# A change to a kernel

A Trainium2 kernel in raw Bass. Each change is traced through the code before it is run; then its result is given, and at the end why.

## The inputs

From the reference program:

~~~python
D_MODEL = 1024
BATCH = 1
SEQ = 128
DEPTH = 2
DEC_BATCH = 1
DEC_SEQ = 256
PAST_LEN = 128
GRID_W = 64
N_MIXERS = 2
N_LAYERS_A = (DEPTH + 1) // 2
N_LAYERS_B = DEPTH // 2
HD_A = 64
H_A = D_MODEL // (2 * HD_A)
H_B = 16
HD_B = D_MODEL // H_B
NA_KH = 8
NA_KW = 16
ROPE_BASE = 10000.0
N_GROUPS = 4
EXP_PER_GROUP = 8
N_EXPERTS = N_GROUPS * EXP_PER_GROUP
TOP_K = 2
D_EXPERT = 512
MOE_BLOCK = 128
Q_BLOCK = 128
LN_EPS = 1e-5
DEEPNORM_ALPHA = (2.0 * DEPTH) ** 0.25
DEEPNORM_BETA = (8.0 * DEPTH) ** -0.25
kernel_name = 'hybrid_diffattn_natten_hmoe_prefix_step'
_drawn_inputs = setup_inputs
def setup_inputs(seed: int = 0) -> dict:
    key = jax.random.key(seed)
    ks = jax.random.split(key, 26)
    f32 = jnp.float32
    D = D_MODEL
    def nrm(k, shape, scale):
        return jax.random.normal(k, shape, f32) * scale
    return {
        'x_prompt': nrm(ks[0], (BATCH, SEQ, D), 1.0),
        'x_sample': nrm(ks[1], (DEC_BATCH, DEC_SEQ, D), 1.0),
        'cache_a_k': nrm(ks[2], (DEC_BATCH, N_LAYERS_A, PAST_LEN, 2 * H_A, HD_A), 1.0),
        'cache_a_v': nrm(ks[3], (DEC_BATCH, N_LAYERS_A, PAST_LEN, H_A, 2 * HD_A), 1.0),
        'cache_b_k': nrm(ks[4], (DEC_BATCH, N_LAYERS_B, PAST_LEN, H_B, HD_B), 1.0),
        'cache_b_v': nrm(ks[5], (DEC_BATCH, N_LAYERS_B, PAST_LEN, H_B, HD_B), 1.0),
        'c': nrm(ks[6], (DEC_BATCH, D), 1.0),
        'c_ctx': nrm(ks[7], (D,), 1.0),
        'w_ada': nrm(ks[8], (DEPTH, D, 6 * D), 0.5 * D ** -0.5),
        'b_ada': nrm(ks[9], (DEPTH, 6 * D), 0.02),
        'ln_g': 1.0 + nrm(ks[10], (DEPTH, 2, D), 0.02),
        'ln_b': nrm(ks[11], (DEPTH, 2, D), 0.02),
        'w_qkv_a': nrm(ks[12], (N_LAYERS_A, D, 3 * D), D ** -0.5),
        'lam_a': nrm(ks[13], (N_LAYERS_A, 4, HD_A), 0.1),
        'subln_a': 1.0 + nrm(ks[14], (N_LAYERS_A, 2 * HD_A), 0.02),
        'w_o_a': nrm(ks[15], (N_LAYERS_A, D, D), DEEPNORM_BETA * D ** -0.5),
        'w_qkv_b': nrm(ks[16], (N_LAYERS_B, D, 3 * D), D ** -0.5),
        'rpb_b': nrm(ks[17], (N_LAYERS_B, H_B, 2 * NA_KH - 1, 2 * NA_KW - 1), 0.02),
        'w_o_b': nrm(ks[18], (N_LAYERS_B, D, D), DEEPNORM_BETA * D ** -0.5),
        'w_rg': nrm(ks[19], (DEPTH, D, N_GROUPS), D ** -0.5),
        'b_rg': nrm(ks[20], (DEPTH, N_GROUPS), 0.01),
        'w_re': nrm(ks[21], (DEPTH, D, N_EXPERTS), D ** -0.5),
        'b_re': nrm(ks[22], (DEPTH, N_EXPERTS), 0.01),
        'w_gate': nrm(ks[23], (DEPTH, N_EXPERTS, D, D_EXPERT), D ** -0.5),
        'w_up': nrm(ks[24], (DEPTH, N_EXPERTS, D, D_EXPERT), D ** -0.5),
        'w_down': nrm(ks[25], (DEPTH, N_EXPERTS, D_EXPERT, D), DEEPNORM_BETA * D_EXPERT ** -0.5),
    }
def setup_inputs(seed=0):
    import zlib
    import numpy as np
    out = dict(_drawn_inputs(seed))
    spreads = {}
    factors = {'cache_b_k': 6.238,
     'cache_b_v': 5.197,
     'lam_a': 8.0,
     'subln_a': 31.501,
     'rpb_b': 200.0,
     'b_rg': 54.463,
     'b_re': 64.0}
    for name, (base, spread) in spreads.items():
        noise = np.random.default_rng([zlib.crc32(name.encode()), seed]).standard_normal(out[name].shape)
        drawn = base * np.exp(spread * noise) if base else spread * noise
        out[name] = jnp.asarray(drawn.astype(out[name].dtype))
    for name, factor in factors.items():
        out[name] = (out[name] * factor).astype(out[name].dtype)
    return out
~~~

## The kernel

This version passes the check below. Parts that the changes do not touch are left out, as marked.

~~~python
from contextlib import ExitStack
import math
import numpy as np
import concourse.bass as bass
from concourse import mybir
P = 128
D = 1024
KD = D // P
NT = 3
LAYERS = 2
HEADS = 16
HD = 64
# ... lines 13 to 20 left out
G = 4
BLK = P // G
FW = DE // G
W = 2 * FW
WD = D // G
NB = (NT * P * TOPK + NE * (BLK - 1)) // BLK
NBX = NB + 2
RING = 6
BASE = (RING, 0, 2 * RING)
# ... lines 30 to 50 left out
NTHR = NT * P // BLK
N_CUM = NE + BUFS
C_ID, C_POS, C_TRI, C_ONE, C_IOTA, C_TOK, C_ROPE, C_WIN, C_BASE, C_LOW, C_THR, C_SPARE, C_SKIP, C_PIECE, C_SEL, C_PAR, C_ZERO = np.cumsum(
# ... lines 54 to 62 left out
def constants():
# ... lines 64 to 66 left out
    c[:, C_POS:C_POS + P] = p[None, :] % BLK
# ... lines 68 to 82 left out
    c[:, C_THR:C_THR + NTHR] = BLK * np.arange(NTHR)[None, :]
# ... lines 84 to 86 left out
    c[:, C_SPARE] = TOPK * NT * P + 1 + p % BLK
    c[:, C_SKIP] = 2.0 * NT * P * (p % BLK)
    c[:, C_PIECE] = p // BLK
    for j in range(G):
        c[j, C_SEL + j * BLK:C_SEL + j * BLK + 2] = 1.0
    return c
def backbone_kernel(nc, x_prompt, x_sample, cache_a_k, cache_a_v, cache_b_k, cache_b_v, c, c_ctx,
# ... lines 94 to 97 left out
    with ctx:
        def sb(name, shape, dt=F32):
            return ctx.enter_context(nc.sbuf_tensor(name, shape, dt))
# ... lines 101 to 103 left out
        def sem(name):
            return ctx.enter_context(nc.semaphore(name))
        def sem2(name):
            return [sem(f"{name}_{l}") for l in range(LAYERS)]
        cst = sb("cst", [P, C_ZERO])
        x = sb("x", [P, NT, D])
        modb = sb("modb", [P, 4, D])
        wr = sb("wr", [P, LAYERS, KD, NG + NE])
        br = sb("br", [P, LAYERS, NG + NE])
        condr = sb("condr", [P, 2, KD])
        cond = sb("cond", [P, KD, BLK])
        modT = sb("modT", [P, 2, 2, KD])
        lnc = sb("lnc", [P, 2, KD])
        nmr = sb("nmr", [P, NT])
        lamb = sb("lamb", [P, 4 * HD])
        lam = sb("lam", [P, 4])
        negm = sb("negm", [P, 2, 2])
        most = sb("most", [P, 4])
        sums = sb("sums", [P, 2, 2, PAIRS])
        sqs = sb("sqs", [P, 2, 4])
        hvar = sb("hvar", [P, 4])
        hrs = sb("hrs", [P, 2, 4])
        htmp = sb("htmp", [P, 4])
        hpol = sb("hpol", [P, 4])
        subc = sb("subc", [P, KD])
        rsum = sb("rsum", [P, 2 * HEADS])
        st = sb("st", [P, 4, 6])
        mv = sb("mv", [P, NT, 2])
        var = sb("var", [P, 8])
        newt = sb("newt", [P, 8])
        rstd = sb("rstd", [P, 8])
        gatew = sb("gatew", [P, 2, NT])
        sloti = sb("sloti", [P, 2 * NT], I32)
        tokf = sb("tokf", [P, NBX + 8])
        gatef = sb("gatef", [P, NBX + 8])
# ... lines 139 to 144 stand in the diff
        qkv, hT, qT, kT, kctx, vctx, o = overlay([
            ("qkv", [P, NT, 3 * D], F32), ("hT", [P, KD, NT * P], F32), ("qT", [P, KD, NT * P], F32),
            ("kT", [P, KD, 4 * P], F32), ("kctx", [P, D], F32), ("vctx", [P, D], F32), ("o", [P, NT, D], F32)])
        sb("large_region", [P, 2 * RING * CH])
        rope, t1 = overlay([("rope", [P, 4, 512], F32), ("t1", [P, D], F32)])
        (btab,) = overlay([("btab", [P, HEADS * BM * GRID_W], F32)])
        yo, xg, place, tokens, xs, gt, late, mst, mbias, sg, hp, hm = overlay([
            ("yo", [P, 2, WD], F32), ("xg", [P, LANES, WD], F32),
            ("place", [P, NT * P], F32), ("tokens", [P, NT * P], F32), ("xs", [P, KD, BLK], F32), ("gt", [P, 2, WD], F32),
            ("late", [P, 3136 - ((LANES + 4) * WD + KD * BLK + 2 * NT * P)], F32), ("mst", [P, 2, 512], F32),
            ("mbias", [G, 2, 512], F32), ("sg", [P, FW], F32), ("hp", [P, FW], F32), ("hm", [P, G, BLK], F32)])
        _, where = overlay([("where_gap", [P, 5184], F32), ("where", [P, 2 * NT * P], F32)])
        sb("small_region", [P, 6144])
        hTf = hT[:, :, :].rearrange("p k n -> p (k n)")
        prob = [hTf[:, 768 * i:768 * (i + 1)].rearrange("p (h n) -> p h n", h=2) for i in range(2)]
# ... lines 160 to 165 stand in the diff
        def tile_ps(t):
            return ps_t[:, 1024 * t:1024 * (t + 1)]
        def acc_at(j, t):
            return (j, t * WD) if t < 2 else (4 + j // 2, j % 2 * WD)
        def acc_tile(t):
            if t < 2:
                return ps[:, 0:G, t * WD:(t + 1) * WD]
            return ps[:, G:G + 2, :].rearrange("p b (j w) -> p (b j) w", w=WD)
        ident = cst[:, C_ID:C_ID + P]
        ones = cst[:, C_ONE:C_ONE + P]
        tri = cst[:, C_TRI:C_TRI + P]
        mdram = nc.dram_tensor("mdram", (LAYERS, 2, 6 * D), F32).ap()
        xmod = nc.dram_tensor("xmod", (NT * P, D), F32).ap()
        bpad = nc.dram_tensor("bpad", (2, HEADS * BM, BREP, P), F32).ap()
        ld_small = sem("ld_small")
        ld_x, ld_wr, cond_zero, lnc_ld = sem("ld_x"), sem("ld_wr"), sem("cond_zero"), sem("lnc_ld")
        st_land = [sem(f"st_land{i}") for i in range(RING)]
# ... lines 183 to 189 stand in the diff
        lam_rdy = sem("lam_rdy")
        pad_done, x2_done = sem("pad_done"), sem("x2_done")
        gt_ld, x2_added = sem("gt_ld"), sem("x2_added")
        bias_ld = sem("bias_ld")
        ld_cond = sem("ld_cond")
        out_done = sem("out_done")
# ... lines 196 to 199 left out
        roped = sem("roped")
        qk_ps, qT_ev, kT_ev = sem2("qk_ps"), sem2("qT_ev"), sem2("kT_ev")
        sc_done, negm_rdy, exp_done, comb_done = sem2("sc_done"), sem2("negm_rdy"), sem2("exp_done"), sem2("comb_done")
        pT_done, pT_ev, pv_done, o_ev, o_rdy = sem2("pT_done"), sem2("pT_ev"), sem2("pv_done"), sem2("o_ev"), sem2("o_rdy")
        oT_ps, oT_rdy = sem2("oT_ps"), sem2("oT_rdy")
        xm_rdy, xmod_w, xT_ps, xT_rdy = sem2("xm_rdy"), sem2("xmod_w"), sem2("xT_ps"), sem2("xT_rdy")
        rt_pe, rt_dve, rt_act = sem2("rt_pe"), sem2("rt_dve"), sem("rt_act")
        tab_rdy, tok_rdy, rt_free = sem("tab_rdy"), sem("tok_rdy"), sem("rt_free")
        lg_rdy, sel_rdy, key_rdy, key_ps = sem("lg_rdy"), sem("sel_rdy"), sem("key_rdy"), sem("key_ps")
        top_rdy, top_ps, x01_rdy = sem("top_rdy"), sem("top_ps"), sem("x01_rdy")
        moe_land = [[sem(f"moe_land{l}_{i}") for i in range(RING)] for l in range(LAYERS)]
        gu_used, dn_used = sem2("gu_used"), sem2("dn_used")
        idx_rdy = sem2("idx_rdy")
        gath = [[sem(f"gath{l}_{i}") for i in range(LANES)] for l in range(LAYERS)]
        xs_rdy, sg_rdy, hm_rdy = sem2("xs_rdy"), sem2("sg_rdy"), sem2("hm_rdy")
        yo_rdy, y_added, y_third = sem2("yo_rdy"), sem2("y_added"), sem2("y_third")
        pe_steps = sem("pe_steps")
        pool_steps, sp_steps = sem("pool_steps"), sem("sp_steps")
        sq_done, sq_rdy, hn_rdy = sem("sq_done"), sem("sq_rdy"), sem("hn_rdy")
        x_rdy, nmr_rdy = sem2("x_rdy"), sem("nmr_rdy")
        h_last, y_out = sem("h_last"), sem("y_out")
# ... lines 221 to 224 left out
        WO0.append(QKV_B + 12)
        MOE0 = [QKV_B, WO0[1] + WO_N]
        def qkv_chunk(l, c):
            return QKV_B + c if l else QKV_A + 3 * c + 2 * max(c - 8, 0)
        def ada_chunk(i, k):
# ... lines 230 to 244 stand in the diff
        UNITS = NT * PAIRS
        ADA_BANK = (6, 6, 7, 6, 7, 6)
        def wait_chunk(eng, n):
            eng.wait_ge(st_land[n % RING], 16 * (n // RING + 1))
        def table(eng, col, lo, hi):
            return eng.value_load(tabi[0:1, bass.ds(col, 1)] if not isinstance(col, int) else tabi[0:1, col:col + 1],
                                  min_val=lo, max_val=hi)
        def wait_apart(eng, step, s, value):
            eng.wait_ge(s, value)
            eng.sem_inc(step, 1)
        def taken(l, s, start):
            return (gu_used[l], start * 2 + (s // 2 + 1)) if s < GU else (dn_used[l], start * 2 + (s - GU + 1))
        def read_up(b):
            return b * 2 + 4
        block = ctx.enter_context(nc.Block())
        @block.sync
        def _(sp):
            def load_ada(i, k):
# ... lines 263 to 269 stand in the diff
                    .then_inc(st_land[n % RING], 16)
            for k in range(KD):
                load_ada(0, k)
            for l in range(LAYERS):
                wq = w_qkv[l].rearrange("a (k p) n -> p (a k) n", k=KD)
                for cidx in range(12):
                    n = qkv_chunk(l, cidx)
                    g, ck = cidx // 4, cidx % 4
                    sp.wait_ge(st_free, n + 1)
                    if l and cidx < RING:
                        wait_apart(sp, sp_steps, *taken(0, n % RING, n_all))
                    sp.dma_start(raw[:, n % RING, :].rearrange("p (k n) -> p k n", k=2),
                                 wq[:, 2 * ck:2 * ck + 2, g * D:(g + 1) * D]).then_inc(st_land[n % RING], 16)
# ... lines 283 to 289 left out
                for c in range(WO_N):
                    n = WO0[l] + c
                    sp.wait_ge(st_free, n + 1)
                    sp.dma_start(raw[:, n % RING, :].rearrange("p (k n) -> p k n", k=2),
                                 wo[:, 2 * c:2 * c + 2, :]).then_inc(st_land[n % RING], 16)
# ... lines 295 to 297 left out
                def load(i, e, base, freed):
                    landed = i * 16
                    for s in range(RING):
                        if freed is None:
                            last = MOE0[l] - 1 - (MOE0[l] - 1 - s) % RING if i == 1 else WO0[l] + WO_N - 1
                            sp.wait_ge(st_free, RING + last + 1)
# ... lines 304 to 331 left out
                with sp.Fori(BUFS, n_load) as i:
                    load(i, table(sp, T_LIST + i, 0, NE - 1), table(sp, T_BASE + i, 0, 2 * RING),
                         table(sp, T_FREE + i, 0, NB))
                landed = n_load * 16
                for s in range(RING):
                    wait_apart(sp, sp_steps, moe_land[l][s], landed)
                for s in range(RING):
                    sp.sem_inc(moe_land[l][s], 16 * (LEAST - 2))
# ... lines 340 to 345 left out
        def _(pool):
# ... lines 347 to 354 left out
            def rows(l, cnd, vec):
                return mdram[l, cnd:cnd + 1, vec * D:(vec + 1) * D].to_broadcast([P, D])
            def load_mod(l, stage):
                for cnd in range(2):
                    for i, vec in enumerate((3 * stage + 1, 3 * stage)):
                        pool.dma_start(modb[:, 2 * cnd + i, :], rows(l, cnd, vec)).then_inc(mod_ld, 16)
            def load_gates(l):
                for cnd in range(2):
                    pool.dma_start(lnb[:, cnd, :], rows(l, cnd, 2)).then_inc(lnb_ld, 16)
            def load_gate_pieces(l):
                for cnd in range(2):
                    for j in range(G):
                        pool.dma_start(gt[j * BLK:(j + 1) * BLK, cnd, :],
                                       mdram[l, cnd:cnd + 1, 5 * D + j * WD:5 * D + (j + 1) * WD].to_broadcast([BLK, WD]))\
# ... lines 369 to 372 left out
            def chain(ins):
                pool.drain()
                return ins
            for l in range(LAYERS):
                ck, cv = ((cache_a_k, cache_a_v), (cache_b_k, cache_b_v))[l]
                if l == 0:
                    pool.wait_ge(st_free, RING + KD)
                pool.dma_start(kctx[:, :], ck[0, 0].rearrange("t h d -> t (h d)")).then_inc(ctx_ld[l], 16)
# ... lines 381 to 390 left out
                            q0 = 64 * hf + 8 * qh
                            pool.dma_start(btab[q0:q0 + 8, :].rearrange("p (a n) -> p a n", n=GRID_W), src)                                .then_inc(bias_ld, 16)
                nk, nv = ((new_a_k, new_a_v), (new_b_k, new_b_v))[l]
                pool.wait_ge(qkv_ev[l], 6)
                pool.dma_start(nk[0, 0].rearrange("t h d -> t (h d)"), qkv[:, 0, D:2 * D]).then_inc(out_done, 16)
# ... lines 396 to 401 stand in the diff
                def head_norm(q):
                    t, half = q // 2, q % 2
                    s0, ss, r = sums[:, t % 2, 0, 4 * half:4 * half + 4], sqs[:, half, :], hrs[:, half, :]
                    pool.wait_ge(exp_done[l], 4 * q + 4)
                    chain(pool.tensor_scalar(hvar[:, :], s0, EPS, None, ALU.mult))
                    chain(pool.tensor_tensor(hvar[:, :], hvar[:, :], s0, ALU.mult))
                    pool.wait_ge(sq_rdy, q + 1)
                    if q >= 2:
                        pool.wait_ge(o_ev[l], q - 1)
# ... lines 411 to 423 left out
                    pool.sem_inc(hn_rdy, 1)
# ... lines 425 to 430 left out
                for t in range(NT):
                    pool.wait_ge(xm_rdy[l], t + 1)
                    pool.dma_start(xmod[t * P:(t + 1) * P, :], o[:, t, :]).then_inc(xmod_w[l], 16)
                    if t < NT - 1:
# ... lines 435 to 437 left out
                        pool.sem_inc(x01_rdy, 1)
                pool.wait_ge(mod_used, l + 1)
                load_gate_pieces(l)
                load_affine(l, 0, modb)
# ... lines 442 to 444 left out
                def gather(b, lane):
# ... lines 446 to 449 left out
                    pool.indirect_dma_start(out=xg[:, lane, :], out_offset=None,
                                            in_=xmod.rearrange("r (j w) -> (r j) w", j=G),
                                            in_offset=bass.IndirectOffsetOnAxis(ap=at, axis=0),
                                            bounds_check=G * NT * P - 1, oob_is_err=False)\
# ... lines 454 to 464 left out
                load_affine(l, 1, modb)
# ... lines 466 to 480 left out
        def _(act):
            small = 0
            def load(dst, src):
                nonlocal small
# ... lines 485 to 488 left out
            act.dma_start(cst[:, :], consts[:, 0:C_ZERO]).then_inc(ld_x, 16)
# ... lines 490 to 493 left out
            act.activation(cond[:, :, 0:2].rearrange("p k c -> p c k"), condr[:, :, :], ACT.Silu).then_inc(cond_rdy, 1)
# ... lines 495 to 497 left out
            def take_ada(i):
                act.wait_ge(st_free, RING + ada_chunk(i, KD - 1) + 1)
                if i == 2 or i == 5:
                    act.wait_ge(mt_ps, 1 + i // 5)
                if i > 2:
                    act.wait_ge(mblk_saved[i % 2], 32 * ((i - 1) // 2))
                act.activation(mst[:, i % 2, :], ps[:, ADA_BANK[i], :], ACT.Copy).then_inc(mblk_ev, 1)
                if i:
                    act.wait_ge(mblk_ev, i + 1)
                    lo = (i % 3) * CH
                    for c in range(2):
                        act.dma_start(mdram[i // 3, c, lo:lo + CH].rearrange("(j n) -> j n", j=G), mst[c:P:BLK, i % 2, :])\
                            .then_inc(mblk_saved[i % 2], 16)
                if i == 3:
                    for r, w in enumerate((ln_g, ln_b)):
                        act.dma_start(mst[2 + r:2 * BLK:BLK, 1, :], w[0, 1].rearrange("(j n) -> j n", j=2)).then_inc(lnc_ld, 16)
# ... lines 514 to 516 left out
            take_ada(0)
# ... lines 518 to 531 left out
            def take_transposed(dst, done, ready, tiles=range(NT)):
                for t in tiles:
# ... lines 534 to 536 left out
            for l in range(LAYERS):
# ... lines 538 to 540 left out
                        for k in range(KD // 2 if t else KD):
                            take_h(t, k).then_inc(hp_act, 1)
                for g in range(3):
                    for t in range(NT):
                        if t < NT - 1:
                            act.wait_ge(qkv_done[l], 2 * g + t + 1)
# ... lines 547 to 556 stand in the diff
                def exps(u):
                    t = u // PAIRS
                    n = keys[t]
                    e = prob[u % 2]
                    act.wait_ge(negm_rdy[l], u + 1)
                    if u >= 2:
# ... lines 563 to 597 left out
                if l == 0:
                    take_ada(5)
# ... lines 600 to 609 left out
                if l == 0:
                    act.wait_ge(nmr_rdy, 1)
                    for t in range(2):
                        act.activation(x[:, t, :].rearrange("p (j w) -> p j w", j=G), acc_tile(t), ACT.Identity,
                                       bias=nmr[:, t:t + 1], scale=rstd[:, t:t + 1])\
                            .then_inc(h_rdy[1], 1)
        @block.tensor
        def _(pe):
            mm = nc.tensor.matmul
            pe.sem_inc(st_free, RING)
            for l in range(LAYERS):
                pe.sem_inc(gu_used[l], 2)
                pe.sem_inc(dn_used[l], 2)
# ... lines 623 to 635 stand in the diff
                             raw[:, n % RING, j * 512:(j + 1) * 512], start=(k == 0), stop=(k == KD - 1))
                ins.then_inc(st_free, 1)
            def by_stride(a, k):
                return a.rearrange("p (c k) -> p k c", k=KD)[:, k, :]
            def by_run(a, k):
                return a[:, k * P:(k + 1) * P]
            def transpose_tiles(src, ready, done, rows=by_stride, tiles=range(NT), least=NT):
                for t in tiles:
                    pe.wait_ge(ready, min(t + 1, least))
                    for k in range(KD):
                        ins = nc.tensor.transpose(tile_ps(t)[:, k * P:(k + 1) * P], rows(src(t), k), ident)
                    ins.then_inc(done, 1)
            def project(lhs, nk, k0, slot, last, tile_done):
                for kk in range(nk):
                    k = k0 + kk
                    for t in range(NT):
                        for hf in range(2):
                            ins = mm(ps[:, 2 * t + hf, :], lhs[:, k, t * P:(t + 1) * P],
                                     raw[:, slot, kk * D + hf * 512:kk * D + (hf + 1) * 512],
# ... lines 655 to 657 left out
                ins.then_inc(st_free, 1)
            for k in range(KD):
# ... lines 660 to 664 left out
                ada_wave(0, k)
# ... lines 666 to 669 left out
            pe.wait_ge(mblk_ev, 1)
            turn_mod(0, 7)
            for l in range(LAYERS):
# ... lines 673 to 675 left out
                else:
                    pe.wait_ge(mblk_ev, 6)
# ... lines 678 to 683 left out
                for g in range(3):
                    if g:
                        pe.wait_ge(qkv_ev[l], 3 * g)
                    for ck in range(4):
                        n = qkv_chunk(l, 4 * g + ck)
# ... lines 689 to 696 stand in the diff
                    pe.wait_ge(roped, 4)
                    pe.wait_ge(mblk_ev, 5)
                pe.wait_ge(qkv_ev[l], 9)
                pe.wait_ge(ctx_ld[l], 32)
                for j in range(PAIRS):
# ... lines 702 to 720 left out
                def scores(u):
# ... lines 722 to 724 left out
                    for h in range(2):
                        ins = mm(ps[:, 2 * (u % 2) + h, 0:keys[t]],
# ... lines 727 to 739 left out
                def attend(u):
# ... lines 741 to 744 left out
                    if l == 0:
                        if u % 4 == 0 and u >= 8:
                            pe.wait_ge(o_ev[l], u // 4 - 1)
                        for i in range(nk):
                            ins = mm(tile_ps(3)[:, lo:lo + P], probT[u % 2][:, 0, i * P:(i + 1) * P], values(t, i, lo, lo + P),
                                     start=(i == 0), stop=(i == nk - 1))
                    else:
                        if u >= 2:
                            pe.wait_ge(o_ev[l], u - 1)
                        for i in range(nk):
                            for h in range(2):
                                ins = mm(ps[HD * h:HD * (h + 1), 6 + u % 2, 0:P], values(t, i, lo + HD * h, lo + HD * (h + 1)),
# ... lines 757 to 763 left out
                        scores(u + 3)
                    if u:
                        attend(u - 1)
                attend(UNITS - 1)
                if l == 0:
                    pe.wait_ge(mblk_ev, 4)
                    pe.wait_ge(lnc_ld, 32)
                    turn_mod(1, 4)
                if l == 0:
                    transpose_tiles(lambda t: o[:, t, :], o_rdy[l], oT_ps[l])
                    pe.wait_ge(oT_rdy[l], NT)
                else:
                    pe.wait_ge(o_ev[l], UNITS)
                def wo_tile(t):
                    for c in range(WO_N):
                        if t == NT - 1 and c == WO_N // 2:
                            logits(0).then_inc(lg_rdy, 1)
                        n = WO0[l] + c
                        if t == 0:
                            wait_chunk(pe, n)
                        for kk in range(2):
                            k = 2 * c + kk
                            for hf in range(2):
                                ins = mm(ps[:, 2 * t + hf, :], oT[:, k, t * P:(t + 1) * P],
                                         raw[:, n % RING, kk * D + hf * 512:kk * D + (hf + 1) * 512],
                                         start=(k == 0), stop=(k == KD - 1))
                        if t == NT - 1:
                            ins.then_inc(st_free, 1)
# ... lines 792 to 803 left out
                def logits(t):
                    pe.wait_ge(xT_rdy[l], t + 1)
                    for k in range(KD):
                        if t == NT - 1 and k == KD // 2:
                            pe.wait_ge(xT_rdy[l], NT + 1)
                        ins = mm(ps[:, 2 * t, 0:w36], qT[:, k, t * P:(t + 1) * P], wr[:, l, k, :],
                                 start=(k == 0), stop=(k == KD - 1))
                    return ins
                def waves(lo, hi):
                    if l == 0:
                        for a in range(lo, hi):
                            ada_wave(5, a)
                wo_tile(0)
                waves(0, 2)
                wo_tile(1)
                turn_x(0)
                if l == 0:
                    pe.wait_ge(ld_wr, 16 * LAYERS * 4)
                wo_tile(2)
                turn_x(1)
                logits(1)
                pe.wait_ge(top_rdy, l + 1)
                mm(ps[0:1, 7, P:P + NE], ones[:, 0:1], rt[:, 384:384 + NE], start=True, stop=True).then_inc(top_ps, 1)
                waves(2, 4)
                turn_x(2)
                logits(2).then_inc(rt_pe[l], 1)
                waves(4, 8)
                pe.wait_ge(rt_dve[l], 1)
                a_all = rt[:, 384:480].rearrange("p (t e) -> p t e", t=NT)
                for t in range(NT):
                    mm(ps[0:NE, 5, 0:1], a_all[:, t, :], ones[:, 0:1], start=(t == 0), stop=(t == NT - 1))
                for t in range(NT):
                    ins = mm(ps[0:1, 5, 64:64 + NE], ones[:, 0:1], a_all[:, t, :], start=(t == 0), stop=(t == NT - 1))
                ins.then_inc(rt_pe[l], 1)
                def running(t):
                    for i in range(t + 1):
                        mm(ps[:, 7, t * NE:(t + 1) * NE], tri if i == t else ones, a_all[:, i, :],
# ... lines 841 to 844 left out
                mm(ps[0:NE, 3, P:P + NE], ones[0:1, 0:NE], rt[0:1, 1400:1400 + NE], start=True, stop=True)
                mm(ps[0:NE, 3, P + NE:P + NE + 1], rt[0:1, 1400:1400 + NE], ones[0:1, 0:1], start=True, stop=True)\
# ... lines 847 to 849 left out
                mm(ps[0:NE, 4, 0:2], rt[0:NE, 1440:1440 + NE], rt[0:NE, 600:602], start=True, stop=True)
                if l == 0:
                    pe.wait_ge(mblk_ev, 6)
                mm(ps[:, 6, 256:257], ones[0:NE, :], rt[0:NE, 601:602], start=True, stop=True)
                mm(ps[:, 3, 0:NE], rt[0:NE, 640:768], rt[0:NE, 1440:1440 + NE], start=True, stop=True).then_inc(rt_pe[l], 1)
                pe.wait_ge(rt_dve[l], 4)
                mm(ps[0:1, 6, T_LIST:T_LIST + NE], cst[0:NE, C_TOK:C_TOK + 1], rt[0:NE, 800:832], start=True, stop=True)
                mm(ps[0:1, 6, T_CUM:T_CUM + N_CUM], rt[0:NE, 600:601], late[0:NE, 228:228 + N_CUM], start=True, stop=True)
                mm(ps[0:1, 6, T_NBLK:T_NBLK + 1], rt[0:NE, 600:601], ones[0:NE, 0:1], start=True, stop=True)\
                    .then_inc(rt_pe[l], 1)
                for i in range(2 * NT):
                    pe.wait_ge(rt_dve[l], 5 + i)
                    ins = mm(ps[:, 7, 64:64 + NBX], where[:, i * P:(i + 1) * P],
# ... lines 863 to 865 left out
                pe.sem_inc(y_added[l], 1)
                pe.wait_ge(x01_rdy, 2 * (l + 1))
                for j in range(G):
                    mm(ps[:, j, :].rearrange("p (t w) -> p t w", t=2), ident, x[:, 0:2, j * WD:(j + 1) * WD],
                       start=True, stop=False)
                for bank in range(G, 2 * NT):
                    mm(ps[:, bank, :], place[:, 0:P], cst[:, 0:512], start=True, stop=False)
                pe.wait_ge(rt_dve[l], 11)
                for i in range(2 * NT):
                    ins = mm(ps[:, 7, 0:NBX], where[:, i * P:(i + 1) * P],
# ... lines 876 to 882 left out
                def add_block(b, last=False):
                    wait_apart(pe, pe_steps, y_added[l], b + 1)
                    pe.wait_ge(yo_rdy[l], b + 1)
                    for n, step in enumerate((((0, 2), (1, 0), (2, 2), (3, 0)), ((0, 0), (1, 1), (2, 0), (3, 1)),
# ... lines 887 to 889 left out
                        for j, t in step:
                            bank, at = acc_at(j, t)
                            ins = mm(ps[:, bank, at:at + WD], place[j * BLK:(j + 1) * BLK, t * P:(t + 1) * P],
                                     yo[j * BLK:(j + 1) * BLK, min(t, 1), :], start=False,
# ... lines 894 to 897 left out
                def gate_up(b, slot, landed):
                    pe.wait_ge(xs_rdy[l], b + 1)
                    for half in range(2):
# ... lines 901 to 903 left out
                        for kk in range(4):
                            k = 4 * half + kk
                            for j in range(G):
                                ins = mm(ps[j * BLK:(j + 1) * BLK, 6, 0:W].rearrange("p (a f n) -> p a f n", a=2, f=G),
                                         xs[:, k, :],
                                         w[:, :, kk * DE:(kk + 1) * DE].rearrange("p a (f j n) -> p a f j n", f=G, j=G)
                                         [:, :, :, j, :], start=(k == 0), stop=(k == KD - 1))
                        ins.then_inc(gu_used[l], 1)
                def down(b, slot, landed):
                    pe.wait_ge(hm_rdy[l], b + 1)
                    for c in range(2):
                        pe.wait_ge(moe_land[l][GU + c], landed)
                        for q in range(2):
                            for j in range(G):
                                ins = mm(ps[j * BLK:(j + 1) * BLK, 7, 0:WD], hm[:, 2 * c + q, :],
# ... lines 919 to 936 left out
                for bank in range(G, 2 * NT):
                    ins = mm(ps[:, bank, :], ident, x[:, 2, (bank - G) * 512:(bank - G + 1) * 512], start=False, stop=False)
# ... lines 939 to 943 left out
                add_block(table(pe, T_NALL, 24, NB + LEAST - 2), True)
        @block.vector
        def _(dve):
            v = nc.vector
            def chain(ins):
# ... lines 949 to 954 stand in the diff
                v.tensor_scalar(modT[:, 1, :, :].rearrange("p c (h k) -> p c h k", h=2), mt[:, 1, 0:2], 1.0, None, ALU.add)
                dve.drain()
            def take_h(t, k):
                c = min(t, 1)
                v.tensor_scalar(hT[:, k, t * P:(t + 1) * P], tile_ps(t)[:, k * P:(k + 1) * P], modT[:, 1, c, k:k + 1],
# ... lines 960 to 962 left out
            dve.sem_inc(mt_rdy, 1)
# ... lines 964 to 983 left out
            def fold(l, stage):
                dve.wait_ge(lnb_ld, 128 * l + 64)
                dve.wait_ge(mod_ld, 64 * (l + 1))
                for sc in (0, 2):
                    chain(v.scalar_tensor_tensor(t1[:, :], modb[:, sc, :], 1.0, lnb[:, 3, :], ALU.add, ALU.mult))
                    v.tensor_tensor(modb[:, sc + 1, :], t1[:, :], modb[:, sc + 1, :], ALU.add)
                    chain(v.scalar_tensor_tensor(modb[:, sc, :], modb[:, sc, :], 1.0, lnb[:, 2, :], ALU.add, ALU.mult))
            def early_picks(l):
# ... lines 992 to 1006 left out
                chain(v.scalar_tensor_tensor(key, top, float(NE), cst[0:1, C_IOTA:C_IOTA + NE], ALU.mult, ALU.add))
# ... lines 1008 to 1015 left out
                dve.drain()
            def layer_norm_rows(l):
                dve.wait_ge(lnb_ld, 128 * l + 64)
                for t in range(NT):
# ... lines 1020 to 1022 left out
                    else:
                        dve.wait_ge(st_free, RING + WO0[l] + WO_N)
# ... lines 1025 to 1028 left out
                    dve.drain()
# ... lines 1030 to 1033 left out
                    chain(v.scalar_tensor_tensor(t1[:, :], x[:, t, :], mv[:, t, 0:1], modb[:, sc, :], ALU.subtract, ALU.mult))
                    v.scalar_tensor_tensor(o[:, t, :], t1[:, :], r, modb[:, sc + 1, :], ALU.mult, ALU.add)\
                        .then_inc(xm_rdy[l], 1)
                    dve.drain()
                    if t == 1:
                        early_picks(l)
                dve.sem_inc(mod_used, 1)
# ... lines 1041 to 1050 left out
            def measure(t):
                parts = [ps[:, j, t * WD:(t + 1) * WD] for j in range(G)] if t < 2 else [ps[:, G + i, :] for i in range(2)]
                for i, part in enumerate(parts):
                    v.bn_stats(st[:, i, :], part)
                dve.drain()
                chain(v.bn_aggr(mv[:, t, :], st[:, 0:len(parts), :].rearrange("p a b -> p (a b)")))
            def in_pieces(row):
                return row.rearrange("p (j w) -> p j w", j=G)
            def finish(t):
                chain(v.scalar_tensor_tensor(in_pieces(t1[:, :]), acc_tile(t), mv[:, t, 0:1], in_pieces(modb[:, 2, :]),
                                             ALU.subtract, ALU.mult))
                v.scalar_tensor_tensor(x[:, t, :], t1[:, :], rstd[:, t:t + 1], modb[:, 3, :], ALU.mult, ALU.add)\
                    .then_inc(x_rdy[1], 1)
                dve.drain()
# ... lines 1065 to 1070 stand in the diff
                                .rearrange("p h a b j -> p (h a) b j")
                            tb = C_ROPE + (t - 1) * 64
                            cosb = cst[:, tb:tb + 32].unsqueeze(1).to_broadcast([P, HEADS, 32])\
                                .rearrange("p h (a j) -> p h a j", a=2)
                            sinb = cst[:, tb + 32:tb + 64].unsqueeze(1).to_broadcast([P, HEADS, 32])\
                                .rearrange("p h (a j) -> p h a j", a=2)
                            x1, x2 = (hv[:, :, b, :].rearrange("p (h a) j -> p h a j", a=2) for b in range(2))
                            tmp = [rope[:, i, :].rearrange("p (h a j) -> p h a j", h=HEADS, a=2) for i in range(4)]
                            v.tensor_tensor(tmp[0], x1, cosb, ALU.mult)
                            v.tensor_tensor(tmp[1], x2, sinb, ALU.mult)
                            v.tensor_tensor(tmp[2], x2, cosb, ALU.mult)
                            chain(v.tensor_tensor(tmp[3], x1, sinb, ALU.mult))
# ... lines 1083 to 1088 stand in the diff
                        part = btab[:, f * 512:(f + 1) * 512].rearrange("p (a n) -> p a n", n=GRID_W)
                        v.tensor_tensor(part, part, cst[:, C_WIN:C_WIN + GRID_W].unsqueeze(1).to_broadcast([P, 8, GRID_W]),
                                        ALU.add)
                    dve.drain()
                for j in range(PAIRS):
                    dve.wait_ge(qk_ps[l], 2 * j + 2)
                    v.tensor_copy(kT[:, j, :], ps[:, 5 + 2 * (j % 2), :]).then_inc(kT_ev[l], 1)
                def maxima(u):
# ... lines 1097 to 1109 left out
                    dve.drain()
# ... lines 1111 to 1124 left out
                def take_o(q):
# ... lines 1126 to 1137 left out
                    dve.drain()
                    dve.sem_inc(o_ev[l], 1)
                    if half:
                        dve.sem_inc(o_rdy[l], 1)
# ... lines 1142 to 1148 left out
                def take_oT(u):
                    t, j = u // PAIRS, u % PAIRS
                    dve.wait_ge(pv_done[l], u + 1)
                    v.tensor_copy(oT[:, j, t * P:(t + 1) * P], ps[:, 6 + u % 2, 0:P]).then_inc(o_ev[l], 1)
# ... lines 1153 to 1182 left out
                if l == 0:
                    take_o(5)
                    for t in range(NT):
                        dve.wait_ge(oT_ps[l], t + 1)
                        v.tensor_tensor(oT[:, :, t * P:(t + 1) * P], tile_ps(t).rearrange("p (k n) -> p k n", k=KD),
                                        subc[:, :].unsqueeze(2).to_broadcast([P, KD, P]), ALU.mult).then_inc(oT_rdy[l], 1)
                for t in range(NT):
                    v.tensor_scalar(tokens[:, t * P:(t + 1) * P], cst[:, C_IOTA:C_IOTA + P], float(t * P), None, ALU.add)
# ... lines 1191 to 1193 left out
                dve.drain()
                dve.sem_inc(yo_rdy[l], 1)
# ... lines 1196 to 1202 left out
                iota = cst[:, C_IOTA:C_IOTA + P]
# ... lines 1204 to 1207 left out
                def first_max(vals, n, mx, one):
                    tmp = col(288, NT * n).rearrange("p (t n) -> p t n", t=NT)
                    low = cst[:, C_LOW:C_LOW + n].unsqueeze(1).to_broadcast([P, NT, n])
# ... lines 1211 to 1247 left out
                chain(v.tensor_scalar(rt[0:NE, 608:608 + NTHR], cst[0:NE, C_THR:C_THR + NTHR], cnt, None, ALU.is_lt))
# ... lines 1249 to 1254 left out
                v.tensor_scalar(rt[0:NE, 640:768], cst[0:NE, C_ONE:C_ONE + P], rt[0:NE, 600:601], None, ALU.mult)
                chain(v.tensor_scalar(rt[0:NE, 1440:1440 + NE], ps[0:NE, 3, P:P + NE], rt[0:NE, 1436:1437], None, ALU.is_gt))
                dve.sem_inc(rt_dve[l], 1)
# ... lines 1258 to 1269 left out
                dve.drain()
                dve.sem_inc(rt_dve[l], 1)
                sp_ = col(928, 96).rearrange("p (t e) -> p t e", t=NT)
                chain(v.tensor_copy(sp_, ps[:, 7, 0:96].rearrange("p (t e) -> p t e", t=NT)))
                chain(v.tensor_scalar(col(768, NE), ps[:, 3, 0:NE], float(BLK), None, ALU.mult))
# ... lines 1275 to 1280 left out
                v.tensor_single_scalar(si[:, 0:6], sloti[:, :], BLK.bit_length() - 1, op=ALU.arith_shift_right)
                chain(v.tensor_single_scalar(si[:, 6:12], sloti[:, :], BLK - 1, op=ALU.bitwise_and))
# ... lines 1283 to 1285 left out
                for k in range(TOPK):
                    v.tensor_scalar(rowf.rearrange("p (t k) -> p t k", k=TOPK)[:, :, k], cst[:, C_TOK:C_TOK + NT],
                                    1.0 + k * NT * P, None, ALU.add)
                dve.drain()
                for i in range(2 * NT):
                    v.tensor_scalar(where[:, i * P:(i + 1) * P], cst[:, C_POS:C_POS + P], sf[:, 6 + i:7 + i], None, ALU.is_equal)
# ... lines 1292 to 1300 left out
                chain(v.scalar_tensor_tensor(tok, empty, cst[:, C_SKIP:C_SKIP + 1], tokf[:, 0:NBX], ALU.mult, ALU.add))
                chain(v.tensor_scalar(tok, tok, 0.0, float(G), ALU.max, ALU.mult))
                v.tensor_scalar(toki[:, 0:NBX], tok, cst[:, C_PIECE:C_PIECE + 1], None, ALU.add).then_inc(tok_rdy, 1)
                v.scalar_tensor_tensor(a_slot, a_slot, 0.0, col(1700, 2 * NT).unsqueeze(2).to_broadcast([P, 2 * NT, NBX]),
                                       ALU.is_gt, ALU.mult).then_inc(rt_dve[l], 1)
                count, third, rest, spare, more, turned = (one_row(a, 1) for a in range(1235, 1241))
                di = one_row(1234, 1).bitcast(I32)
                dummies, cum, paired, tail = (one_row(a, N_CUM) for a in (1500, 1600, 1640, 1540))
                chain(v.tensor_scalar(count, ps[0:1, 6, 256:257], float(LEAST), None, ALU.max))
                chain(v.tensor_scalar(di, count, 43.0, None, ALU.mult))
                v.tensor_tensor(spare, count, ps[0:1, 6, 256:257], ALU.subtract)
# ... lines 1312 to 1314 left out
                chain(v.scalar_tensor_tensor(rest, third, -float(BUFS), count, ALU.mult, ALU.add))
# ... lines 1316 to 1325 left out
                chain(v.tensor_scalar(paired, cst[0:1, C_PAR:C_PAR + N_CUM], rest, float(BASE[0]), ALU.is_equal, ALU.mult))
                chain(v.tensor_tensor(paired, paired, cst[0:1, C_BASE:C_BASE + N_CUM], ALU.subtract))
                chain(v.tensor_tensor(paired, paired, tail, ALU.mult))
                v.tensor_tensor(tabi[:, T_BASE:T_TRIO], paired, cst[0:1, C_BASE:C_BASE + N_CUM], ALU.add)
# ... lines 1330 to 1338 left out
                dve.drain()
                dve.sem_inc(tab_rdy, 1)
# ... lines 1341 to 1348 left out
                dve.drain()
                dve.sem_inc(rt_free, 1)
# ... lines 1351 to 1367 left out
                def body(b, lane, lanes, turn):
                    hidden(b)
                    take_x(b + 1, (lane + 1) % lanes, turn + (lane + 1) // lanes)
                    if isinstance(b, int) and b == 0:
                        dve.wait_ge(gt_ld, 32 * G * (l + 1))
# ... lines 1373 to 1376 left out
                for lane in range(LANES):
                    body(lane, lane, LANES, 0)
                    if lane == 0:
                        dve.wait_ge(lnb_ld, 128 * l + 96)
                        chain(centre_rows(NT - 1, modb))
                    if lane == 1:
                        spread_rows(NT - 1, modb).then_inc(x2_done, 1)
                        dve.drain()
# ... lines 1385 to 1393 left out
                dve.drain()
                dve.sem_inc(xs_rdy[l], LEAST - 3)
                dve.sem_inc(hm_rdy[l], LEAST - 2)
                dve.wait_ge(y_added[l], n_blk + 2)
                chain(v.memset(place[:, :], 0.0))
                dve.sem_inc(yo_rdy[l], LEAST - 2)
# ... lines 1400 to 1402 left out
                if l == 0:
# ... lines 1404 to 1415 left out
                    for t in range(NT):
                        scale_rows(t, modb)
                        dve.sem_inc(x_rdy[l], 1)
# ... lines 1419 to 1448 left out
~~~

## The check

Each version is built for the chip and then run in the instruction-level simulator with its race detector on. The run must end, and the outputs must be finite and agree with the reference within bounds. A version can fail by a data race, a semaphore race, a deadlock, NaN or inf, wrong values, a read of memory that it has not written, or a refusal by the build. The simulator fills memory that was never written with NaN and refuses most reads of bytes that still belong to an earlier tile.

## Change 1, to the kernel above

~~~diff
--- before.py
+++ after.py
@@ -139,6 +139,7 @@
         toki = sb("toki", [P, NBX + 8], I32)
         idx = sb("idx", [P, LANES], I32)
         tabi = sb("tabi", [1, T_N], I32)
+        one_col = sb("one_col", [P, 2, BLK])
         (ring,) = overlay([("ring", [P, BUFS * RING, CH], F32)])
         raw = ring[:, 0:RING, :]
         sb("raw_region", [P, RING * CH])
@@ -160,6 +161,7 @@
         probT = [hTf[:, 768 * (2 + i):768 * (3 + i)].rearrange("p (h n) -> p h n", h=2) for i in range(2)]
         oT = qT
         lnb = kT[:, :, :].rearrange("p k n -> p (k n)").rearrange("p (v d) -> p v d", v=4)
+        acc = modb[:, :, :].rearrange("p (c v) d -> p c (v d)", c=2)
         rt = modb[:, 0:2, :].rearrange("p a d -> p (a d)")
         ps_t = ctx.enter_context(nc.psum_tensor("ps", [P, 8 * 512], F32))
         ps = ps_t[:, :].rearrange("p (b n) -> p b n", b=8)
@@ -183,7 +185,7 @@
         st_free = sem("st_free")
         cond_rdy = sem("cond_rdy")
         mt_ps, mt_rdy, hp_act, hp_dve = sem("mt_ps"), sem("mt_rdy"), sem("hp_act"), sem("hp_dve")
-        mbias_ld = sem("mbias_ld")
+        mbias_ld, ada_dve = sem("mbias_ld"), sem("ada_dve")
         mblk_saved = [sem(f"mblk_saved{i}") for i in range(2)]
         mblk_ev = sem("mblk_ev")
         mod_ld, mod_used, lnb_ld = sem("mod_ld"), sem("mod_used"), sem("lnb_ld")
@@ -230,15 +232,16 @@
             if i == 0:
                 return k
             if i < 3:
-                a = (i - 1) * KD + k
-                return qkv_chunk(0, a // 2) + 1 + a % 2
+                return qkv_chunk(0, k) + i
             if i < 5:
-                a = (i - 3) * KD + k
-                return qkv_chunk(0, 8 + a // 4) + 1 + a % 4
+                return qkv_chunk(0, 8 + k // 2) + 1 + 2 * (i - 3) + k % 2
             return WO0[0] - 2 + k if k < 2 else ADA1 + k - 2
         def waves_of(c):
-            first, count = (2 * c, 2) if c < 8 else (4 * c - 16, 4)
-            return [(1 + a // KD, a % KD) for a in range(first, first + count)]
+            if c < 8:
+                return [(1, c), (2, c)]
+            return [(i, 2 * (c - 8) + a) for i in (3, 4) for a in range(2)]
+        SUMMED = [(2, k) for k in range(KD)] + [(4, k) for k in range(2, KD)]
+        MBIAS = (16, 48, 48, 80, 80, 96)
         w_qkv, w_o = [w_qkv_a, w_qkv_b], [w_o_a, w_o_b]
         keys = [P, 3 * P, 3 * P]
         key0 = [0, P, P]
@@ -263,7 +266,7 @@
                 n = ada_chunk(i, k)
                 lo = (i % 3) * CH
                 sp.wait_ge(st_free, n + 1)
-                if k == 0:
+                if k == (2 if 0 < i < 5 else 0):
                     sp.dma_start(mbias[:, i % 2, :], b_ada[i // 3, lo:lo + CH].rearrange("(j n) -> j n", j=G))\
                         .then_inc(mbias_ld, 16)
                 sp.dma_start(raw[:, n % RING, :], w_ada[i // 3].rearrange("(p k) n -> p k n", k=KD)[:, k, lo:lo + CH])\
@@ -396,6 +399,7 @@
                 pool.wait_ge(qkv_ev[l], 9)
                 pool.dma_start(nv[0, 0].rearrange("t h d -> t (h d)"), qkv[:, 0, 2 * D:3 * D]).then_inc(out_done, 16)
                 if l == 0:
+                    pool.wait_ge(st_free, RING + ada_chunk(4, KD - 1) + 1)
                     pool.wait_ge(mblk_saved[0], 32)
                     pool.wait_ge(mblk_saved[1], 32)
                 load_mod(l, 1)
@@ -547,10 +551,9 @@
                         else:
                             act.wait_ge(st_free, RING + qkv_chunk(l, 4 * g + 3) + 1)
                         act.activation(qkv[:, t, g * D:(g + 1) * D], tile_ps(t), ACT.Copy).then_inc(qkv_ev[l], 1)
-                    if l == 0:
-                        take_ada(1 + g)
-                    if l == 0 and g == 2:
-                        take_ada(4)
+                    if l == 0 and g:
+                        take_ada(2 * g - 1)
+                        take_ada(2 * g)
                 for j in range(PAIRS):
                     act.wait_ge(qk_ps[l], 2 * j + 1)
                     act.activation(qT[:, j, :], ps[:, 4 + 2 * (j % 2), 0:NT * P], ACT.Copy, scale=SCALE).then_inc(qT_ev[l], 1)
@@ -623,13 +626,28 @@
             pe.wait_ge(cond_rdy, 1)
             lo, hi, after = (pe.alloc_register(n) for n in ("block_lo", "block_hi", "block_after"))
             def ada_wave(i, k):
-                if k == 2:
-                    pe.wait_ge(mbias_ld, 16 * (i + 1))
+                n = ada_chunk(i, k)
+                if (i, k) in SUMMED:
+                    pe.wait_ge(ada_dve, SUMMED.index((i, k)) + 1)
+                    if k < KD - 1:
+                        pe.sem_inc(st_free, 1)
+                        return
+                    for c in range(2):
+                        for j in range(G):
+                            mm(ps[j * BLK:(j + 1) * BLK, ADA_BANK[i], :], one_col[:, c, :], acc[:, c, j * 512:(j + 1) * 512],
+                               start=(i == 2 and c == 0), stop=False)
+                    pe.wait_ge(mbias_ld, MBIAS[i])
+                    for j in range(G):
+                        ins = mm(ps[j * BLK:(j + 1) * BLK, ADA_BANK[i], :], cst[0:G, C_SEL + j * BLK:C_SEL + (j + 1) * BLK],
+                                 mbias[:, i % 2, :], start=False, stop=True)
+                    ins.then_inc(st_free, 1)
+                    return
+                if k == (KD - 1 if i else 2):
+                    pe.wait_ge(mbias_ld, MBIAS[i])
                 if k == KD - 1:
                     for j in range(G):
                         mm(ps[j * BLK:(j + 1) * BLK, ADA_BANK[i], :], cst[0:G, C_SEL + j * BLK:C_SEL + (j + 1) * BLK],
                            mbias[:, i % 2, :], start=False, stop=False)
-                n = ada_chunk(i, k)
                 wait_chunk(pe, n)
                 for j in range(G):
                     ins = mm(ps[j * BLK:(j + 1) * BLK, ADA_BANK[i], :], cond[:, k, :],
@@ -689,8 +707,8 @@
                         wait_chunk(pe, n)
                         project(hT, 2, 2 * ck, n % RING, ck == 3, qkv_done[l])
                         if l == 0:
-                            if g == 2 and ck in (0, 2):
-                                pe.wait_ge(mblk_ev, 2 + ck // 2)
+                            if g == 2 and ck == 0:
+                                pe.wait_ge(mblk_ev, 3)
                             for i, kk in waves_of(4 * g + ck):
                                 ada_wave(i, kk)
                 if l == 0:
@@ -949,6 +967,20 @@
                 dve.drain()
                 return ins
             v.memset(cond[:, :, :], 0.0).then_inc(cond_zero, 1)
+            chain(v.memset(one_col[:, :, :], 0.0))
+            for cnd in range(2):
+                v.memset(one_col[:, cnd, cnd:cnd + 1], 1.0)
+            def add_ada(i, k):
+                n = ada_chunk(i, k)
+                wait_chunk(dve, n)
+                for cnd in range(2):
+                    w, by, to = raw[:, n % RING, :], cond[:, k, cnd:cnd + 1], acc[:, cnd, :]
+                    if k == (0 if i == 2 else 2):
+                        ins = v.tensor_scalar(to, w, by, None, ALU.mult)
+                    else:
+                        ins = v.scalar_tensor_tensor(to, w, by, to, ALU.mult, ALU.add)
+                ins.then_inc(ada_dve, 1)
+                dve.drain()
             def take_mod(bank):
                 mt = ps[:, bank, :].rearrange("p (k v h c) -> p v c h k", k=4, v=2, h=2)
                 v.tensor_copy(modT[:, 0, :, :].rearrange("p c (h k) -> p c h k", h=2), mt[:, 0, 0:2])
@@ -1065,6 +1097,8 @@
             for l in range(LAYERS):
                 if l == 0:
                     for g in range(2):
+                        for a in range(4 * g, 4 * g + 4):
+                            add_ada(2, a)
                         dve.wait_ge(qkv_ev[l], 3 * (g + 1))
                         for t in range(1, NT):
                             hv = qkv[:, t, g * D:(g + 1) * D].rearrange("p (h a b j) -> p h a b j", a=2, b=2, j=16)\
@@ -1083,6 +1117,9 @@
                             v.tensor_tensor(x1, tmp[0], tmp[1], ALU.subtract)
                             v.tensor_tensor(x2, tmp[2], tmp[3], ALU.add).then_inc(roped, 1)
                             dve.drain()
+                    dve.wait_ge(st_free, RING + ada_chunk(2, KD - 1) + 1)
+                    for a in range(2, KD):
+                        add_ada(4, a)
                 else:
                     dve.wait_ge(bias_ld, 32 * BREP)
                     for f in range(12):
~~~

### Trace

1. The hunks, in order.
 - `one_col` [P, 2, BLK] is a new SBUF tensor, 256 bytes per partition.
 - `acc` is a view of all of `modb`, [P, 2, 2048].
 - `ada_dve` is a new semaphore.
 - `ada_chunk` and `waves_of` interleave waves 1 with 2 and 3 with 4. `SUMMED` and `MBIAS` are new tables.
 - `load_ada` loads the bias at k == 2 for i 1 to 4, into `mbias[:, i % 2]`.
 - Pool waits on `st_free` before `load_mod(0, 1)`.
 - ACT takes ada 1, 2 after g = 1 and ada 3, 4 after g = 2.
 - `ada_wave` on PE gains the summed path, with a bare `pe.sem_inc(st_free, 1)`, `one_col` matmuls into banks 7 and 7, and later bias waits.
 - PE waits `mblk_ev >= 3` at g == 2, ck == 0.
 - DVE gains the memsets and `add_ada`.
 - DVE calls `add_ada(2, ..)` and `add_ada(4, ..)`.

2. Chunk map. `ada_chunk(0, k)` is k, so QKV_A is taken as 8; only differences matter below. For c < 8, qkv_chunk = 8 + 3c, and the waves follow as (1,c) at +1 and (2,c) at +2. For c = 8 to 11 it is 32, 37, 42, 47. At c = 11 the waves are (3,6) = 48, (3,7) = 49, (4,6) = 50, (4,7) = 51. `waves_of(11)` gives `[(3,6),(3,7),(4,6),(4,7)]`, in the same order. The map is one to one.

3. Arithmetic of the summed path. `add_ada` forms acc[p,c,n] = sum over k of w·cond[p,k,c], with k = 0 (i = 2) or k = 2 (i = 4) overwriting. `one_col[:, c, :]` has ones only in column c, so output row c of each quadrant gets the partition sum. For i = 2 the c = 0 matmul starts each quadrant. For i = 4, (4,0) started it and later matmuls add. `SUMMED.index` is k for i = 2 and k + 6 for i = 4, matching the DVE order. The values are right.

4. `one_col` and `acc` ordering. The zero memset is drained before the ones. PE reads `one_col` only after `ada_dve >= 8`, past several `dve.drain()` calls. Does add_ada(4,2) overwrite `acc` while (2,7) reads it? DVE waits `st_free >= RING + 31 + 1`, and the last matmul of (2,7) carries that increment. Pool's `load_mod` waits for chunk 51 likewise. Both close. In-place `scalar_tensor_tensor` on fp32 SBUF operands all starting at partition 0 is legal.

5. Deadlock. PE at (2,0) waits for DVE, and DVE waits only for chunk 10 to land. DVE at g = 0 then waits `qkv_ev >= 3`, which ACT gives after c = 3; PE needs only `ada_dve >= 4` there, already given. At c = 7 PE needs 8, and DVE needs only `qkv_ev >= 3` and landings. ACT's take_ada(2) follows (2,7), and PE at c = 8 waits `mblk_ev >= 3` = ada 0, 1, 2. Waves 3 and 4 then need DVE only past chunk 31. No cycle.

6. PSUM. Waves 1 and 3 use bank 6, waves 2 and 4 bank 7. `pe.wait_ge(mblk_ev, 3)` at c = 8 covers reuse of both, and `mblk_ev >= 5` still stands before the qk use of banks 6 and 7. `mblk_saved` thresholds hold for i = 3 and 4: each needs 32 from i = 1 and i = 2.

7. The bare `pe.sem_inc(st_free, 1)`. It follows the (1,c) matmuls, whose last one carries its own increment of `st_free`. The Trainium skill's PSUM page says a sequencer instruction waits only for earlier ones to be dispatched, not completed. Is there an order through `ada_dve`? DVE waits only on `st_land`, never on the (1,c) matmul. So the increment for (2,c) may arrive before that of (1,c), and the SP wait for chunk (1,c)+6 can be met by the wrong increment. No drain stands between. In time, the DVE pass over 2 x 2048 fp32 values gives the matmul ample room, but this is a fault in ordering.

8. `mbias` for early trips. i = 0: loaded at chunk 0, wait 16. i = 1 loads at chunk 15 into slot 1, i = 2 at chunk 16 into slot 0; the latter waits `st_free >= 17`, so chunks through 10 are free and the wave 0 read is over. PE waits 48 at (1,7): all of 16 + 16 + 16. No later bias DMA can be out yet: i = 3 loads at chunk 38, needing chunk 32 free. Clean.

9. `mbias` for waves 3, 4, 5. i = 3 loads at chunk 38 into slot 1 and i = 4 at chunk 40 into slot 0. PE waits `MBIAS[3]` = 80 at (3,7), chunk 49. i = 5 loads at k == 0, `WO0[0] - 2` = 52 (chunks are contiguous after 51), again slot 1. Its wait is `sp.wait_ge(st_free, n + 1)` = 53, which is 6 + 47: chunks 0 to 46 free. Chunk 46 is (4,5), in c = 10. So SP may issue the bias of i = 5 before PE has reached chunk 49.

10. Does anything else hold SP back? Chunks 47 to 51 are issued before it, each with a smaller `st_free` threshold, so they impose nothing. The lines that call `load_ada(5, ..)` are left out; the printed function has only the `st_free` wait, and the diff leaves those calls untouched. In the old map (3,7) was chunk 32 + 5 + 1 + 3 = 41, and wave 4's bias wait at k == 2 was at chunk 45, both before 46. The old gate was enough; the new one is not.

11. Consequences. After (4,5), PE still has the c = 11 projection of twelve 512-column matmuls, then (3,6), before (3,7). A small bias DMA can land in that time. First, `pe.wait_ge(mbias_ld, 80)` at (3,7) is unordered with the 16 increments of the i = 5 DMA. Those could fill the count in place of i = 4's. The DMA page of the Trainium skill warns that two DMAs in flight on one semaphore can meet a wait before the first has fully landed. Second, `mbias[:, 1, :]` is then read by the selector matmuls for i = 3 while the i = 5 DMA may write it: a data race, and wrong bias values if it wins.

12. Weighing. The same missing order gives both a semaphore race at the wait on `mbias_ld` and a data race at the matmul just after it; the `st_free` increment of step 7 is a further semaphore race, met earlier in the program. The wait comes before the read, so the semaphore fault is forecast first, with the data race on `mbias` slot 1 as the close alternative. Sizes, arithmetic and progress look sound.

Verdict before the run: it fails with a semaphore race (chance of passing: 6 in 100).

### Result

The version failed with a semaphore race.

~~~text
SemaphoreRace: SP (I-82) waits for semaphore $111 st_free >= 15, which can be met by PE (I-2200) (incremented it to 15) and also by PE (I-2207) (incremented it to 17): on hardware the wait may pass after either.
~~~

## Trying a fix

Step 7 found this: I-2200, making 15, is chunk 8's projection; I-2207, making 17, is the bare increment for chunk 10, unordered after pending matmuls; I-82 is SP's wait for chunk 14. Steps 9 to 11 give the second missing order, on mbias slot 1; both are repaired.

~~~diff
--- before.py
+++ after.py
@@ -267,5 +267,5 @@
                 lo = (i % 3) * CH
                 sp.wait_ge(st_free, n + 1)
-                if k == (2 if 0 < i < 5 else 0):
+                if k == (2 if i else 0):
                     sp.dma_start(mbias[:, i % 2, :], b_ada[i // 3, lo:lo + CH].rearrange("(j n) -> j n", j=G))\
                         .then_inc(mbias_ld, 16)
@@ -631,4 +631,5 @@
                     pe.wait_ge(ada_dve, SUMMED.index((i, k)) + 1)
                     if k < KD - 1:
+                        pe.wait_ge(st_free, RING + n)
                         pe.sem_inc(st_free, 1)
                         return
~~~

PE's wait for RING + n counts every earlier free, so the bare increment follows them and cannot deadlock. Wave 5's bias moves to k == 2, likely chunk 58, whose wait for 59 lies past both reads and both waits for 80; PE needs it only at k == 7. The wait adds no storage. Left-out ADA1 and a fault hidden by the early stop are the remaining risks. Chance of passing: 84 in 100.

The patched version passed the check.

The run confirms that the reported race is gone; the patched version was not run on a chip. It cures the ordering fault: each of the twelve bare increments now follows the frees before it. At those points PE gives up queueing later work behind unfinished matmuls. The `mbias` hunk was not tested alone, and no message reported its fault. The cure there rests on the left-out `ADA1`, which the forecast guessed as 58.

## Why change 1 failed

The PSUM page of the Trainium skill states the rule: an increment attached to an engine instruction fires on completion, while a sequencer increment waits only for dispatch. Before the change, each chunk that PE used in `ada_wave` and `project` was freed by `then_inc` on its last matmul, so the counts arrived in order. By the same rule a chip could overwrite weights still being read (not run).

The trace in hindsight. The forecast of a semaphore race was right. Step 7 found the reported increment, but step 12 put the wait on `mbias_ld` first; the message names `st_free`.

Step 7 is false in "gives the matmul ample room": in `add_ada(2, 0)` DVE waits only for chunk 10 to land, and it may finish before PE reaches (1,0). It also named only the wait for "chunk (1,c)+6", which is 16 at c = 0; the reported wait is 15, for chunk 14.

Steps 9 to 11 recount correctly: 53 - 6 = 47 frees chunks 0 to 46, before (3,7) at 49. That fault was not reported. Steps 2 and 9 rest on left-out chunk bases.

To carry over. When work moves off TensorE and its slot is then freed by a bare `sem_inc` on the PE queue, check whether earlier matmuls increment the same semaphore. The bare increment does not wait for them to complete, so a wait that counts one of them but not the bare increment can be met early, unless the bare increment is ordered after that wait or after the increments that the wait counts.
